# A change to a kernel

A Trainium2 kernel in Tile. Each change is traced through the code before it is run; then its result is given, and at the end why.

## The inputs

From the reference program:

~~~python
D_MODEL = 2048
BATCH = 1
SEQ = 256
DEPTH = 2
GRID_W = 64
HEAD_DIM = 128
NA_HEADS = D_MODEL // HEAD_DIM
NA_WIN_ROWS = 8
NA_WIN_COLS = 16
DIL_GROUPS = ((128, 1), (512, 4), (2048, 16))
DIL_HEADS = 8
ROPE_THETA = 500000.0
ROPE_DIM = HEAD_DIM // 4
D_FF = 4 * D_MODEL
N_MIXERS = 2
BLOCK_Q = 128
EPS = 1e-6
NEG = -1e30
kernel_name = "hybrid_natten_dilated_encoder"
_drawn_inputs = setup_inputs
def setup_inputs(seed: int = 0) -> dict:
    key = jax.random.key(seed)
    ks = jax.random.split(key, 16)
    f32 = jnp.float32
    G = len(DIL_GROUPS)
    def w(k, shape, fan_in):
        return jax.random.normal(k, shape, f32) * (fan_in ** -0.5)
    def gain(k):
        return 1.0 + 0.02 * jax.random.normal(k, (D_MODEL,), f32)
    return {
        "x": jax.random.normal(ks[0], (BATCH, SEQ, D_MODEL), f32),
        "na_norm": gain(ks[1]),
        "na_wqkv": w(ks[2], (D_MODEL, 3 * NA_HEADS * HEAD_DIM), D_MODEL),
        "na_rpb": 0.1 * jax.random.normal(ks[3], (NA_HEADS, 2 * NA_WIN_ROWS - 1, 2 * NA_WIN_COLS - 1), f32),
        "na_wo": w(ks[4], (NA_HEADS * HEAD_DIM, D_MODEL), NA_HEADS * HEAD_DIM),
        "ffn0_norm": gain(ks[5]),
        "ffn0_w1": w(ks[6], (D_MODEL, D_FF), D_MODEL),
        "ffn0_w2": w(ks[7], (D_FF, D_MODEL), D_FF),
        "dil_norm": gain(ks[8]),
        "dil_wqkv": w(ks[9], (D_MODEL, G * 3 * DIL_HEADS * HEAD_DIM), D_MODEL),
        "dil_wo": w(ks[10], (DIL_HEADS * HEAD_DIM, D_MODEL), DIL_HEADS * HEAD_DIM),
        "ffn1_norm": gain(ks[11]),
        "ffn1_w1": w(ks[12], (D_MODEL, D_FF), D_MODEL),
        "ffn1_w2": w(ks[13], (D_FF, D_MODEL), D_FF),
        "final_norm": gain(ks[14]),
    }
def setup_inputs(seed=0):
    import zlib
    import numpy as np
    out = dict(_drawn_inputs(seed))
    spreads = {}
    factors = {'na_norm': 7.214,
     'na_rpb': 2.717,
     'ffn0_norm': 2.935,
     'dil_norm': 8.0,
     'ffn1_norm': 12.824,
     'final_norm': 7.816}
    for name, (base, spread) in spreads.items():
        noise = np.random.default_rng([zlib.crc32(name.encode()), seed]).standard_normal(out[name].shape)
        drawn = base * np.exp(spread * noise) if base else spread * noise
        out[name] = __import__('jax').numpy.asarray(drawn.astype(out[name].dtype))
    for name, factor in factors.items():
        out[name] = (out[name] * factor).astype(out[name].dtype)
    return out
~~~

## The kernel

This version passes the check below. Parts that the changes do not touch are left out, as marked.

~~~python
from contextlib import ExitStack
import concourse.bass as bass
import concourse.tile as tile
from concourse import mybir
from concourse.masks import make_identity
from concourse._compat import with_exitstack
F32 = mybir.dt.float32
F32R = mybir.dt.float32r
AF = mybir.ActivationFunctionType
ALU = mybir.AluOpType
AX = mybir.AxisListType
P = 128
T = 256
D = 2048
KT = D // P
NB = D // 512
HD = 128
DFF = 8192
EPS = 1e-6
SCALE = HD ** -0.5
GRID_W = 64
ROWS = T // GRID_W
RPB = 15 * 31
class Step:
    def __init__(self, kind, loads, quarters):
        self.kind = kind
        self.loads = loads
        self.quarters = quarters
        self.evac = []
        self.after = [[] for _ in range(4)]
        self.tasks = [[] for _ in range(4)]
        self.post = []
        self.hi, self.lo = [None] * 7, [None] * 7
@with_exitstack
def tile_encoder(ctx: ExitStack, tc: tile.TileContext, ins, out):
    nc = tc.nc
    const = ctx.enter_context(tc.tile_pool(name="const", bufs=1))
    xpool = ctx.enter_context(tc.tile_pool(name="xpool", bufs=4))
    opool = ctx.enter_context(tc.tile_pool(name="opool", bufs=4))
    wpool = ctx.enter_context(tc.tile_pool(name="wpool", bufs=3))
    hlpool = ctx.enter_context(tc.tile_pool(name="hlpool", bufs=4))
    small = ctx.enter_context(tc.tile_pool(name="small", bufs=4))
    psum = ctx.enter_context(tc.tile_pool(name="psum", bufs=1, space=bass.MemoryType.PSUM))
    ctx.enter_context(tc.manual_schedule())
    small.tile([P, 8], F32, name="half_line", tag="half_line", bufs=1)
    x = const.tile([P, 2, D], F32, name="x")
    ident = const.tile([P, P], F32, name="ident")
    make_identity(nc, ident)
    warm = const.tile([P, 1], F32, name="warm")
    nc.vector.memset(warm, 1.0)
    nc.scalar.sqrt(warm, warm)
    gT = const.tile([P, 4, KT], F32, name="gT")
    namask = const.tile([P, GRID_W], F32, name="namask")
    banks = psum.tile([P, 8, 512], F32, name="banks")
    class Part:
        pool = guard = None
        def begin(self, name):
            self.end()
            self.name = name
            self.guard = tc.tile_pool(name=name, bufs=1, reuse_waits="tile")
            self.pool = self.guard.__enter__()
        def end(self):
            if self.guard is not None:
                self.guard.__exit__(None, None, None)
                self.guard = None
    part = Part()
    part.begin("attention")
    def scratch(shape, name):
        if part.name[0] == "f":
            return part.pool.tile(shape, F32, name=name, tag="t", bufs=2)
        return part.pool.tile(shape, F32, name=name, tag="p", bufs=5)
    class Banks:
        pair, single = 2, 1
        spare, order = [], None
        def acc(self):
            self.pair, self.order = (self.pair + 1) % 3, None
            return banks[:, 2 * self.pair:2 * self.pair + 2, :]
        def misc(self):
            if steps[now["i"]].kind == "a":
                self.single = 1 - self.single
                n = 6 + self.single
            else:
                n = self.spare.pop(0)
            return banks[:, n, :].rearrange("p (a t) -> p a t", t=T)
# ... lines 85 to 87 left out
    steps = []
    def load(i):
        if i >= len(steps):
            return
        s = steps[i]
        s.w = wpool.tile([P, 4, 512], F32, name="w", tag="w")
        if i:
            for src, lo, hi in s.loads:
                nc.sync.dma_start(s.w[:, lo:hi, :], src)
    def load_half(i, u):
        nc.sync.dma_start(steps[i].w[:, 2 * u:2 * u + 2, :], steps[i].loads[0][0][:, 2 * u:2 * u + 2, :])
    def subtract(engine, out, a, b):
        engine.tensor_tensor(out=out, in0=a, in1=b, op=ALU.subtract)
    def add(engine, out, a, b):
        engine.tensor_tensor(out=out, in0=a, in1=b, op=ALU.add)
    def two_parts(s, u):
        hi = hlpool.tile([P, 2, 512], F32R, name="wh", tag="wh")
        lo = hlpool.tile([P, 2, 512], F32R, name="wl", tag="wl")
        for a in range(2):
            s.hi[2 * u + a], s.lo[2 * u + a] = hi[:, a, :], lo[:, a, :]
        return hi, lo
    def prep(i, n):
# ... lines 110 to 112 left out
        if s.kind == "x":
            prep_x(s, n)
        elif n in (1, 3):
            u = n // 2
            if s.kind == "s":
# ... lines 118 to 120 left out
            if i == 0:
                for a in range(2):
                    split(hi[:, a], lo[:, a], part[:, a])
            else:
                split(hi, lo, part)
    def prep_x(s, n):
        w = s.w
        if n == 0:
            t = s.sums = part.pool.tile([P, 3, 512], F32, name="sums", tag="sums", bufs=1)
            add(nc.vector, t[:, 0:2, :], w[:, 1:3, :], w[:, 0, :].unsqueeze(1).to_broadcast([P, 2, 512]))
            add(nc.vector, t[:, 2, :], t[:, 1, :], w[:, 1, :])
            add(nc.vector, w[:, 0, :], t[:, 2, :], w[:, 3, :])
        elif n == 1:
            hi, lo = two_parts(s, 1)
            split(hi, lo, w[:, 2:4, :])
            s.hs = part.pool.tile([P, 3, 512], F32R, name="hs", tag="hs", bufs=2)
            nc.scalar.copy(s.hs, s.sums)
        elif n == 2:
            ls = part.pool.tile([P, 3, 512], F32R, name="ls", tag="ls", bufs=2)
            subtract(nc.vector, ls, s.sums, s.hs.bitcast(F32))
            for a in range(3):
                s.hi[4 + a], s.lo[4 + a] = s.hs[:, a, :], ls[:, a, :]
        else:
            hi, lo = two_parts(s, 0)
            split(hi, lo, w[:, 0:2, :])
    def block(w, k, c):
        return w[k, c // 512].rearrange("p (a n) -> p a n", n=512)
    def split(dst_hi, dst_lo, src):
        nc.scalar.copy(dst_hi, src)
        nc.vector.tensor_tensor(out=dst_lo, in0=src, in1=dst_hi.bitcast(F32), op=ALU.subtract)
    def three(o, left, right, start, stop):
        nc.tensor.matmul(o, left[0], right[0], start=start, stop=False)
        nc.tensor.matmul(o, left[0], right[1], start=False, stop=False)
        nc.tensor.matmul(o, left[1], right[0], start=False, stop=stop)
    def gemm_cols(w, col, xT, nk, done):
        acc = {}
        made = []
        for k in range(nk):
            def quarter(s, n, k=k):
                if k == 0:
                    if s is steps[0]:
                        n = (0, 2, 1, 3)[n]
                    if n % 2 == 0:
                        acc[n // 2] = ps.acc()
                    js, parts = range(n // 2 * 2, n // 2 * 2 + 2), range(n % 2 * 2, n % 2 * 2 + 2)
                else:
                    js, parts = range(4), (n,)
                for j in js:
                    o = acc[j // 2][:, j % 2, :]
                    cs = slice(j * P, (j + 1) * P)
                    for a in parts:
                        xt = xT[k][:, a]
                        first = k == 0 and a == 0
                        last = k == nk - 1 and a == 3
                        nc.tensor.matmul(o, s.hi[a][:, cs], xt.rearrange("p h t -> p (h t)"),
                                         start=first, stop=False)
                        nc.tensor.matmul(o[:, :T], s.lo[a][:, cs], xt[:, 0, :],
                                         start=False, stop=last)
            s = Step("a", [(block(w, k, col), 0, 4)], quarter)
            steps.append(s)
            made.append(s)
        for j in range(2):
            def ev(j=j):
                b = part.pool.tile([P, 2, T], F32, name="b", tag="b", bufs=2)
                nc.scalar.copy(b, acc[j][:, :, T:])
                z = part.pool.tile([P, 2, T], F32, name="z", tag="z", bufs=2)
                nc.vector.tensor_tensor(out=z, in0=acc[j][:, :, :T], in1=b, op=ALU.add)
                acc[("z", j)] = z
            made[-1].evac.append(ev)
        made[-1].post.append(lambda: done([acc[("z", j)] for j in range(2)]))
        return made
    def products(o, s, xt, a, ts_, start, stop):
        xh, xl = xt[:, a, 0, ts_], xt[:, a, 1, ts_]
        three(o, (xh, xl), (s.hi[a], s.lo[a]), start, stop)
    def gemm_rows(w, col, xT, ks, acc, first_k, last_k):
        made = []
        for k in ks:
            def quarter(s, a, k=k):
                if k == first_k and a == 0:
                    pair = ps.acc()
                    for tb in range(2):
                        acc[tb] = pair[:, tb, :]
                for tb in range(2):
                    products(acc[tb], s, xT[k], a, slice(tb * P, (tb + 1) * P),
                             k == first_k and a == 0, k == last_k and a == 3)
            s = Step("a", [(block(w, k, col), 0, 4)], quarter)
            steps.append(s)
            made.append(s)
        return made
    def sum_banks():
        if ps.order is None:
            l = ps.pair
            a, b = (l + 1) % 3, (l + 2) % 3
            ps.order = [2 * a, 2 * a + 1, 2 * b, 2 * b + 1, 6, 7, 2 * l, 2 * l + 1]
        order, ps.order = ps.order, ps.order[4:] + ps.order[:4]
        ps.spare = order[4:]
        ps.taken = {q: order[n] for n, q in enumerate(("2", "4", "S", "3", "1", "6", "7", "5"))}
        return ps.taken
    QUARTERS = (0, 0), (1, 0), (1, 1), (0, 1)
    STD = {(0, 0): "2", (0, 1): "3", (1, 0): "4", (1, 1): "S"}
    def gemm_pair(w, cp, A, sums_of, order, finish, split_end=False, negated=False):
        made, q = [], {}
        first_x = [n for n, o in enumerate(order) if o[0] == "x"]
        touched = set()
        def left(pair, which):
            t, u = A[pair // 2], 2 * (pair % 2)
            if which in ("S2", "S3", "S4"):
                c = sums_of[pair]
                return [c[:, h, ("S3", "S2", "S4").index(which), :] for h in range(2)]
            a, ts_ = {"A11": (0, 0), "A12": (1, 0), "S1": (0, 1), "A21": (0, 1), "A22": (1, 1)}[which]
            return [t[:, u + a, h, ts_ * P:(ts_ + 1) * P] for h in range(2)]
        def product(bank, a, b, last):
            if not q:
                q.update({k: banks[:, n, :] for k, n in sum_banks().items()})
            three(q[bank], a, b, bank not in touched, last)
            touched.add(bank)
        X = (("1", "A11", 2), ("2", "A12", 3), ("6", "S2", 6), ("7", "S3", 4), ("4", "A22", 0), ("3", "S4", 1),
             ("5", "S1", 5))
        for n, (kind, pair) in enumerate(order):
            k, u = pair // 2, pair % 2
            loads = [(w[k, 2 * cp + c].rearrange("p (a n) -> p a n", n=512)[:, 2 * u:2 * u + 2, :],
                      2 - 2 * c, 4 - 2 * c) for c in (1, 0)]
            if kind == "x":
                def quarter(s, m, pair=pair, n=n):
                    for bank, a, b in X[2 * m:2 * m + 2]:
                        product(bank, left(pair, a), (s.hi[b], s.lo[b]), n == first_x[-1] and bank in "1567")
            else:
                def quarter(s, m, pair=pair, n=n):
                    tb, c = QUARTERS[m]
                    for kk in range(2):
                        b = 2 * (1 - c) + kk
                        a = (("A11", "A12"), ("A21", "A22"))[tb][kk]
                        product(STD[tb, c], left(pair, a), (s.hi[b], s.lo[b]), n == len(order) - 1 and kk == 1)
            s = Step(kind, loads, quarter)
            s.even = pair % 2 == 0
            steps.append(s)
            made.append(s)
        if split_end:
            ends = made[-2:]
            for e, s in enumerate(ends):
                def quarter(s, m, e=e):
                    tb, m = m // 2, m % 2
                    pair = order[len(order) - 2 + m][1]
                    for kk in range(2):
                        b = 2 * (1 - e) + kk
                        a = (("A11", "A12"), ("A21", "A22"))[tb][kk]
                        product(STD[tb, e], left(pair, a), (ends[m].hi[b], ends[m].lo[b]), m == 1 and kk == 1)
                s.quarters = quarter
        def begin(m):
            if m == 0:
                C = q["C"] = part.pool.tile([P, 4, 512], F32, name="C", tag="C")
                nc.scalar.copy(C[:, 0, :], q["1"])
                subtract(nc.vector, C[:, 1, :], q["6"], C[:, 0, :])
            elif m == 1:
                ab = (q["7"], q["C"][:, 1, :]) if negated else (q["C"][:, 1, :], q["7"])
                subtract(nc.vector, q["C"][:, 2, :], *ab)
            elif m == 2 and negated:
                C = q["C"]
                subtract(nc.vector, C[:, 3, :], q["5"], C[:, 2, :])
                add(nc.vector, C[:, 1, :], C[:, 1, :], q["5"])
            elif m == 2:
                add(nc.vector, q["C"][:, 1::2, :], q["C"][:, 1:3, :], q["5"].unsqueeze(1).to_broadcast([P, 2, 512]))
        s = made[first_x[-1] + 1]
        for m in range(3):
            s.after[0 if s is made[-1] else m].append(lambda m=m: begin(m))
        finish(made, q)
        return made
    def last_sum(q, tb, c, out):
        C, own = q["C"][:, 2 * tb + c, :], q[STD[tb, c]]
        if (tb, c) == (1, 0):
            subtract(nc.vector, out, own, C)
        else:
            add(nc.vector, out, C, own)
    class Norm:
        def __init__(self, n, perm, pairs=()):
            self.n, self.perm = n, perm
            self.pairs, self.sums = pairs, {}
            self.xT = [None] * NB
            self.ss = small.tile([P, 2, NB], F32, name="ss", tag="ss", bufs=2)
        def squares(self, c):
            for tb in range(2):
                junk = scratch([P, 512], "junk")
                nc.scalar.activation(junk, x[:, tb, c * 512:(c + 1) * 512], AF.Square,
                                     accum_out=self.ss[:, tb, c:c + 1])
        def transposes(self, c, half):
            self.tp = ps.misc()
            for a in range(2):
                kt = 4 * c + 2 * half + a
                for tb in range(2):
                    nc.tensor.transpose(self.tp[:, a, tb * P:(tb + 1) * P], x[:, tb, kt * P:(kt + 1) * P], ident)
        def parts(self, c, half):
            if half == 0:
                self.xT[c] = xpool.tile([P, 4, 2, T], F32R, name="xT", tag="xT")
            xT = self.xT[c]
            if 2 * c + half in self.pairs:
                raw = scratch([P, 2, T], "gx")
# ... lines 317 to 319 left out
                self.sums[2 * c + half] = part.pool.tile([P, 2, 3, P], F32R, name="xs", tag="xs", bufs=len(self.pairs))
                sums_and_parts(raw, xT, half, self.sums[2 * c + half])
                return
            for which, a in [(which, 2 * half + a) for which in ("hi", "lo") for a in range(2)]:
                src = self.tp[:, a % 2, :]
                hi, lo = xT[:, a, 0, :], xT[:, a, 1, :]
                if self.perm:
                    src = src.rearrange("p (j s r) -> p r s j", s=4, r=4)
# ... lines 328 to 330 left out
                if which == "hi":
                    nc.scalar.activation(hi, src, AF.Copy, scale=g)
                elif self.perm:
                    gx = scratch([P, T], "gx")
                    nc.vector.tensor_scalar(out=gx.rearrange("p (r s j) -> p r s j", s=4, r=4), in0=src,
                                            scalar1=g, scalar2=None, op0=ALU.mult)
                    nc.vector.tensor_tensor(out=xT[:, a, 1, :], in0=gx, in1=xT[:, a, 0, :].bitcast(F32),
                                            op=ALU.subtract)
                else:
                    nc.vector.scalar_tensor_tensor(out=lo, in0=src, scalar=g, in1=hi.bitcast(F32),
                                                   op0=ALU.mult, op1=ALU.subtract)
        def rstd(self):
            r = rsqrt_mean(self.ss)
            self.r = r
            self.rw = small.tile([P, 2, P], F32, name="rw", tag="rw", bufs=1)
            nc.vector.tensor_copy(self.rw, r.unsqueeze(2).to_broadcast([P, 2, P]))
        def rows(self):
            self.bc_ps = ps.misc()
            for tb in range(2):
                nc.tensor.matmul(self.bc_ps[:, 0, tb * P:(tb + 1) * P], self.rw[:, tb, :], ident,
                                 start=True, stop=True)
        def rows_out(self):
            self.bc = small.tile([P, T], F32, name="rbc", tag="rbc", bufs=1)
            src, dst = self.bc_ps[:, 0, :], self.bc
            if self.perm:
                src = src.rearrange("p (j s r) -> p r s j", s=4, r=4)
                dst = dst.rearrange("p (r s j) -> p r s j", s=4, r=4)
            nc.vector.tensor_copy(dst, src)
        def cols(self):
            self.r_ps = ps.misc()
            for tb in range(2):
                nc.tensor.matmul(self.r_ps[:, 0, 2 * tb:2 * tb + 2], self.bc[:, tb * P:(tb + 1) * P],
                                 ident[:, 0:2], start=True, stop=True)
        def cols_out(self):
            self.r = small.tile([P, 2], F32, name="rstd", tag="rstd", bufs=2)
            nc.vector.tensor_copy(self.r, self.r_ps[:, 0, 0:4].rearrange("p (t u) -> p t u", u=2)[:, :, 0])
    def sums_and_parts(raw, t, half, sums):
        c = scratch([P, 3, P], "c")
        a11, a21, a12, a22 = raw[:, 0, :P], raw[:, 0, P:], raw[:, 1, :P], raw[:, 1, P:]
        subtract(nc.vector, c[:, 0, :], a11, a21)
        subtract(nc.vector, a21, a21, a22)
        subtract(nc.vector, c[:, 1, :], a11, a21)
        subtract(nc.vector, c[:, 2, :], a12, c[:, 1, :])
        hi, lo = (t[:, 2 * half:2 * half + 2, h, :] for h in range(2))
        nc.scalar.copy(hi, raw)
        nc.scalar.copy(sums[:, 0], c)
        subtract(nc.vector, lo, raw, hi.bitcast(F32))
        subtract(nc.vector, sums[:, 1], c, sums[:, 0].bitcast(F32))
    def rsqrt_mean(ss):
        a = small.tile([P, 2], F32, name="ms", tag="ms", bufs=2)
        nc.vector.tensor_reduce(out=a, in_=ss, op=ALU.add, axis=AX.X)
        nc.vector.tensor_scalar(out=a, in0=a, scalar1=1.0 / D, scalar2=EPS, op0=ALU.mult, op1=ALU.add)
        r = small.tile([P, 2], F32, name="rstd", tag="rstd", bufs=2)
        nc.scalar.sqrt(r, a)
        nc.vector.reciprocal(r, r)
        u = small.tile([P, 2], F32, name="ru", tag="ru", bufs=2)
        nc.vector.tensor_tensor(out=u, in0=r, in1=r, op=ALU.mult)
        nc.vector.tensor_tensor(out=u, in0=u, in1=a, op=ALU.mult)
        nc.vector.tensor_scalar(out=u, in0=u, scalar1=-0.5, scalar2=1.5, op0=ALU.mult, op1=ALU.add)
        nc.vector.tensor_tensor(out=r, in0=r, in1=u, op=ALU.mult)
        return r
    def add_rows(made, col_block, acc, norm, chunk_done):
        cs = slice(col_block * 512, (col_block + 1) * 512)
        for tb in range(2):
            made[-1].evac.append(lambda tb=tb: nc.vector.tensor_tensor(
                out=x[:, tb, cs], in0=x[:, tb, cs], in1=acc[tb], op=ALU.add))
        if norm is not None:
            made[-1].post.append(lambda: norm().squares(col_block))
        if chunk_done is not None:
            chunk_done(made[-1], col_block)
    later = []
    late = []
    def run_late():
        if late:
            late.pop(0)()
    fin = []
    def at(i, pe=None, post=None, quarter=1):
        later.append((i, pe, post, quarter))
    later_after = []
    def at_after(i, n, f):
        later_after.append((i, n, f))
    def pending_norm(get, bc):
        def chunk_done(step, c, delay=0, late=0):
            i = steps.index(step)
            for half in range(2):
                at(i + 1 + delay, lambda half=half: get().transposes(c, half), lambda half=half: get().parts(c, half),
                   quarter=1 + half + late)
            if c == NB - 1:
                at(i, None, lambda: get().rstd())
                if bc:
                    at(i + 2, lambda: get().rows(), lambda: get().rows_out())
                if get().perm:
                    at(i + 3, lambda: get().cols(), lambda: get().cols_out())
# ... lines 424 to 428 left out
    def split_v(acc, r):
        hi = part.pool.tile([P, 2, 512], F32R, name="v", tag="mid", bufs=9)
        lo = part.pool.tile([P, 2, 512], F32R, name="v", tag="mid", bufs=9)
        for tb in range(2):
            nc.scalar.activation(hi[:, tb, :], acc[tb], AF.Copy, scale=r[:, tb:tb + 1])
        for tb in range(2):
            nc.vector.scalar_tensor_tensor(out=lo[:, tb, :], in0=acc[tb], scalar=r[:, tb:tb + 1],
                                           in1=hi[:, tb, :].bitcast(F32), op0=ALU.mult, op1=ALU.subtract)
        return hi, lo
    class NaHeads:
        def __init__(self, c):
            self.c = c
        def load_bias(self, h):
            if h == 0:
                pool, tag = ((opool, "o"), (part.pool, "bias"))[self.c % 2]
                self.bias = pool.tile([P, 4, 6, GRID_W], F32, name="bias", tag=tag)
            for e in range(2):
                nc.sync.dma_start(self.bias[e * GRID_W:(e + 1) * GRID_W, h],
                                  bass.AP(rpb.tensor, (self.c * 4 + h) * RPB + (5 - e) * 31 - 48,
                                          [[1, GRID_W], [31, 6], [1, GRID_W]]))
        def mask_bias(self):
            v = self.bias.rearrange("p h o c -> p (h o) c")
            nc.vector.tensor_tensor(out=v, in0=v, in1=namask.unsqueeze(1).to_broadcast([P, 24, GRID_W]),
                                    op=ALU.add)
        def qk(self, which):
            t = [part.pool.tile([P, 4, T], F32R, name="qk", tag="mid", bufs=9) for _ in range(2)]
            setattr(self, which, t)
            scale = SCALE if which == "q" else 1.0
            def done(zs):
                for z in zs:
                    nc.vector.scalar_tensor_tensor(
                        out=z, in0=z, scalar=scale, in1=n0.bc.unsqueeze(1).to_broadcast([P, 2, T]),
                        op0=ALU.mult, op1=ALU.mult)
                for j, z in enumerate(zs):
                    split(t[0][:, 2 * j:2 * j + 2, :], t[1][:, 2 * j:2 * j + 2, :], z)
            return done
        def v_out(self, acc):
            self.v = split_v(acc, n0.r)
        def s1_pe(self, h):
            s = ps.misc()
            self.s = s
            for tb in range(2):
                three(s[:, tb, :], [q[:, h, tb * P:(tb + 1) * P] for q in self.q],
                      [k[:, h, :] for k in self.k], True, True)
        def s1_post(self, h):
            p = part.pool.tile([P, 2, T], F32, name="p", tag="p", bufs=5)
            for tb in range(2):
                nc.vector.tensor_tensor(out=p[:, tb, :].rearrange("p (r c) -> p r c", c=GRID_W),
                                        in0=self.s[:, tb, :].rearrange("p (r c) -> p r c", c=GRID_W),
                                        in1=self.bias[:, h, 2 - 2 * tb:6 - 2 * tb, ::-1], op=ALU.add)
            softmax(p)
            setattr(self, f"p{h}", p)
        def s2_pe(self, h):
            pt = ps.misc()
            self.pt = pt
            p = getattr(self, f"p{h}")
            for kt in range(2):
                for tb in range(2):
                    nc.tensor.transpose(pt[:, kt, tb * P:(tb + 1) * P], p[:, tb, kt * P:(kt + 1) * P], ident)
        def s2_post(self, h):
            t = [part.pool.tile([P, 2, T], F32R, name="pT", tag="p", bufs=5) for _ in range(2)]
            split(t[0], t[1], self.pt)
            setattr(self, f"pT{h}", t)
        def s3_pe(self, h):
            o = ps.misc()
            self.o = o
            pT = getattr(self, f"pT{h}")
            for kt in range(2):
                three(o[:, 0, :], [v[:, kt, h * P:(h + 1) * P] for v in self.v], [t[:, kt, :] for t in pT],
                      kt == 0, kt == 1)
        def s3_post(self, h):
            if na_oT[self.c] is None:
                na_oT[self.c] = opool.tile([P, 4, 2, T], F32R, name="oT", tag="o")
            t = na_oT[self.c]
            split(t[:, h, 0, :], t[:, h, 1, :], self.o[:, 0, :])
    def softmax(p):
        m = small.tile([P, 2], F32, name="m", tag="m")
        nc.vector.tensor_reduce(out=m, in_=p, op=ALU.max, axis=AX.X, negate=True)
        z = small.tile([P, 2], F32, name="sum", tag="sum")
        for tb in range(2):
            nc.scalar.activation(p[:, tb, :], p[:, tb, :], AF.Exp, bias=m[:, tb:tb + 1],
                                 accum_out=z[:, tb:tb + 1])
        nc.vector.reciprocal(z, z)
        for tb in range(2):
            nc.vector.tensor_scalar(out=p[:, tb, :], in0=p[:, tb, :], scalar1=z[:, tb:tb + 1], scalar2=None,
                                    op0=ALU.mult)
    wqkv = ins["na_wqkv"]
    NA_TASKS = ("s1", 0), ("s1", 1), ("s2", 0), ("s1", 2), ("s3", 0), ("s2", 1), ("s1", 3), ("s3", 1), \
        ("s2", 2), ("s3", 2), ("s2", 3), ("s3", 3)
    for c in range(4):
        H = NaHeads(c)
        H.done = {}
        for n, which in enumerate("qk"):
            made = gemm_cols(wqkv, n * D + c * 512, n0.xT, 4, lambda zs, H=H, which=which: H.done[which](zs))
            made[-1].evac.insert(0, lambda H=H, which=which: H.done.__setitem__(which, H.qk(which)))
        i = steps.index(made[0])
        for h in range(4):
            at(i + h - (2 if c else 1), None, lambda H=H, h=h: H.load_bias(h))
        acc = {}
        made = gemm_rows(wqkv, 2 * D + c * 512, n0.xT, range(4), acc, 0, 3)
        made[-1].evac.append(lambda H=H, acc=acc: H.v_out(acc))
        i = steps.index(made[0])
        at(i, None, H.mask_bias)
        for n, (task, h) in enumerate(NA_TASKS):
            at(i + 1 + n, lambda H=H, h=h, task=task: getattr(H, task + "_pe")(h),
               lambda H=H, h=h, task=task: getattr(H, task + "_post")(h))
    def out_rows(w, xT, nk, norm, chunk_done, order):
        accs = [{} for _ in range(NB)]
        for c, k in order:
            made = gemm_rows(w, c * 512, xT, [k], accs[c], 0, nk - 1)
            if k == nk - 1:
                add_rows(made, c, accs[c], norm, chunk_done)
    def begin_norm(n, perm, pairs=()):
        norms[n] = Norm(n, perm, pairs)
        return pending_norm(lambda: norms[n], n == 2)
    FF_PAIRS = (2, 4, 6)
    def ff_order(pairs, order=range(8)):
        return [("x" if k in pairs else "s", k) for k in order]
    parts = {len(steps) + 9: "feed-forward"}
    out_rows(ins["na_wo"], na_oT, 4, lambda: norms[1], begin_norm(1, False, FF_PAIRS),
             [(c, k) for c in range(3) for k in range(3)] + [(c, 3) for c in range(3)] + [(3, k) for k in range(4)])
    def ffn(norm, w1, w2, next_norm, next_done):
        for g in range(4):
            last = g == 3
            pairs2 = (3, 5) if last else (2, 3, 5, 6)
            hT, sums = [None] * 4, {}
            def hidden(made, q, cp, hT=hT, sums=sums, pairs2=pairs2, last=last):
                i = steps.index(made[-1]) + 1
                def squared_relu(tb, n):
                    c = q["C"][:, 2 * tb + n, :]
                    nc.scalar.activation(c, c, AF.Relu, scale=norm.r[:, tb:tb + 1])
                    nc.scalar.activation(c, c, AF.Square)
                for m, (tb, n) in enumerate(QUARTERS):
                    made[-1].after[m].append(lambda tb=tb, n=n: last_sum(q, tb, n, q["C"][:, 2 * tb + n, :]))
                    at_after(i, m, lambda tb=tb, n=n: squared_relu(tb, n))
                for r in range(4):
                    held = {}
                    def pe(r=r, held=held):
                        held["t"] = t = ps.misc()
                        for a in range(2):
                            f = 2 * r + a
                            for tb in range(2):
                                nc.tensor.transpose(t[:, a, tb * P:(tb + 1) * P],
                                                    q["C"][:, 2 * tb + f // 4, f % 4 * P:(f % 4 + 1) * P], ident)
                    def post(r=r, held=held):
                        c, half, pair = 2 * cp + r // 2, r % 2, 4 * cp + r
                        if half == 0:
                            hT[c] = opool.tile([P, 4, 2, T], F32R, name="hT", tag="o")
                        if pair in pairs2:
                            raw = part.pool.tile([P, 2, T], F32, name="h", tag="h", bufs=2)
                            nc.scalar.copy(raw, held["t"])
                            def parts_of(c=c, half=half, raw=raw, pair=pair):
                                sums[pair] = part.pool.tile([P, 2, 3, P], F32R, name="hs", tag="hsum", bufs=4)
                                sums_and_parts(raw, hT[c], half, sums[pair])
                            steps[i + (2 + r if cp else 2 * r - 1)].after[1].append(parts_of)
                        else:
                            to = hT[c][:, 2 * half:2 * half + 2]
                            split(to[:, :, 0, :], to[:, :, 1, :], held["t"])
                    at(i + 1, pe, post, quarter=r)
            for cp in range(2):
                gemm_pair(w1, 2 * g + cp, norm.xT, norm.sums, ff_order(FF_PAIRS), lambda made, q, cp=cp: hidden(made, q, cp))
            w2g = w2[4 * g:4 * (g + 1)]
            def to(cp, tb, c):
                return x[:, tb, cp * 1024 + c * 512:cp * 1024 + (c + 1) * 512]
            def residual(made, q, cp, parted, last=last):
                def put(tb, c):
                    add(nc.vector, to(cp, tb, c), to(cp, tb, c), q[STD[tb, c]])
                def early(n):
                    o = x[:, n, cp * 1024:(cp + 1) * 1024]
                    add(nc.vector, o, o, q["C"][:, 2 * n:2 * n + 2, :].rearrange("p a n -> p (a n)"))
                def bring():
                    nc.gpsimd.dma_start(x[:, :, cp * 1024:(cp + 1) * 1024],
                                        q["C"].rearrange("p (t a) n -> p t (a n)", t=2), accum_op=ALU.add)
                if not parted:
                    i = steps.index(made[-1])
                    if last:
                        for n in range(2):
                            made[-1].after[n].append(lambda n=n: early(n))
                    else:
                        at_after(i + 1, 1, bring)
                    for m, (tb, c) in enumerate(QUARTERS):
                        made[-1].after[m].append(lambda tb=tb, c=c: put(tb, c))
                    if last:
                        for c in (2 * cp, 2 * cp + 1):
                            made[-1].post.append(lambda c=c: next_norm().squares(c))
                            if next_done is not None:
                                next_done(made[-1], c, c % 2)
                    return
                for n in range(2):
                    made[-2 if next_done is not None else -3].evac.append(lambda n=n: early(n))
                for tb in range(2):
                    made[-2].after[1 + 2 * tb].append(lambda tb=tb: put(tb, 0))
                made[-2].post.append(lambda: next_norm().squares(NB - 2))
                if next_norm() in fin:
                    for tb in range(2):
                        made[-1].after[1 + 2 * tb].append(lambda tb=tb: fin[0].finish(tb, lambda: put(tb, 1)))
                    return
                for tb in range(2):
                    made[-1].after[1 + 2 * tb].append(lambda tb=tb: put(tb, 1))
                made[-1].post.append(lambda: next_norm().squares(NB - 1))
                made[-2].post.append(lambda: ps.spare.extend([ps.taken["2"], ps.taken["4"]]))
                next_done(made[-2], NB - 2, late=1)
                next_done(made[-1], NB - 1, late=1)
            for cp in range(2):
                parted = last and cp == 1
                order = range(8) if last or not cp else (0, 2, 3, 1, 5, 4, 6, 7)
                if parted:
                    order = ((0, 1, 2, 4, 3, 5, 6, 7), (0, 1, 3, 2, 5, 4, 6, 7))[next_done is None]
                gemm_pair(w2g, cp, hT, sums, ff_order(pairs2, order), lambda made, q, cp=cp, parted=parted: residual(made, q, cp, parted),
                          parted, negated=True)
    ffn(norms[1], ins["ffn0_w1"], ins["ffn0_w2"], lambda: norms[2], begin_norm(2, True))
    parts[len(steps)] = "attention"
    n2 = norms[2]
    dil_oT = [None] * 2
    rope = {}
    def load_rope():
        for name in ("rope_c", "rope_s"):
            rope[name] = part.pool.tile([32, T], F32, name=name)
            nc.scalar.dma_start(rope[name], ins[name])
    def make_rope():
        dm = part.pool.tile([P, 2, 512], F32, name="dmask", tag="mid", bufs=9)
        nc.scalar.dma_start(dm, ins["dmask"].rearrange("p (t k) -> p t k", t=2))
        rope["mask"] = dm
        for which, scale in (("q", SCALE), ("k", 1.0)):
            a = part.pool.tile([P, T], F32, name="ra", tag="ra" + which)
            b = part.pool.tile([32, T], F32, name="rb", tag="rb" + which)
            nc.vector.tensor_scalar(out=a, in0=n2.bc, scalar1=scale, scalar2=None, op0=ALU.mult)
            nc.vector.tensor_tensor(out=b, in0=a[:32], in1=rope["rope_s"], op=ALU.mult)
            nc.vector.tensor_tensor(out=a[:32], in0=a[:32], in1=rope["rope_c"], op=ALU.mult)
            rope[which] = (a, b)
    SWAP = [(i + 16) % 32 for i in range(32)]
    class DilHeads:
        def __init__(self, hh):
            self.hh = hh
            self.q, self.k, self.v, self.sc = {}, {}, {}, {}
        def qk(self, which, g):
            dt = F32R if g == 0 else F32
            t = [part.pool.tile([P, 4, T], dt, name="qk", tag="mid", bufs=9) for _ in range(2 if g == 0 else 1)]
            getattr(self, which)[g] = t
            a, b = rope[which]
            def turn(j, z):
                o = z if g == 0 else t[0][:, 2 * j:2 * j + 2, :]
                sh = part.pool.tile([32, 2, T], F32, name="sh", tag="p", bufs=5)
                nc.vector.stream_shuffle(sh, z[:32], SWAP)
                nc.vector.tensor_tensor(out=sh, in0=sh, in1=b.unsqueeze(1).to_broadcast([32, 2, T]), op=ALU.mult)
                nc.vector.tensor_tensor(out=o, in0=z, in1=a.unsqueeze(1).to_broadcast([P, 2, T]), op=ALU.mult)
                nc.vector.tensor_tensor(out=o[:32], in0=o[:32], in1=sh, op=ALU.add)
            def parts(j, z):
                if g == 0:
                    split(t[0][:, 2 * j:2 * j + 2, :], t[1][:, 2 * j:2 * j + 2, :], z)
            def done(zs):
                late.append(lambda: turn(0, zs[0]))
                late.append(lambda: [turn(1, zs[1]), parts(0, zs[0])])
                late.append(lambda: parts(1, zs[1]))
            return done
        def v_out(self, g, acc):
            if g == 0:
                self.v[g] = split_v(acc, n2.r)
                return
            t = part.pool.tile([P, 2, 512], F32, name="v", tag="mid", bufs=9)
            self.v[g] = t
            for tb in range(2):
                nc.scalar.activation(t[:, tb, :], acc[tb], AF.Copy, scale=n2.r[:, tb:tb + 1])
        def s1_pe(self, h, g):
            s = ps.misc()
            self.s = s
            n = T if g == 0 else P
            for tb in range(2):
                blk = slice(tb * P, (tb + 1) * P)
                keys = slice(0, T) if g == 0 else blk
                q, k = [t[:, h, blk] for t in self.q[g]], [t[:, h, keys] for t in self.k[g]]
                if g == 0:
                    three(s[:, tb, :], q, k, True, True)
                else:
                    nc.tensor.matmul(s[:, tb, :n], q[0], k[0], start=True, stop=True)
        def s1_post(self, h, g):
            if h % 2 == 0 and g == 0:
                self.sc[h // 2] = opool.tile([P, 2, 2, 512], F32, name="sc", tag="o")
            p = self.sc[h // 2][:, h % 2]
            ks = (slice(0, 256), slice(256, 384), slice(384, 512))[g]
            n = T if g == 0 else P
            nc.vector.tensor_tensor(out=p[:, :, ks], in0=self.s[:, :, :n], in1=rope["mask"][:, :, ks], op=ALU.add)
            if g == 2:
                softmax(p)
        def s2_pe(self, h):
            p = self.sc[h // 2][:, h % 2]
            self.pt = [ps.misc() for _ in range(2)]
            for tb in range(2):
                blk = slice(tb * P, (tb + 1) * P)
                for kt in range(2):
                    nc.tensor.transpose(self.pt[0][:, kt, blk], p[:, tb, kt * P:(kt + 1) * P], ident)
                for g in (1, 2):
                    nc.tensor.transpose(self.pt[1][:, g - 1, blk], p[:, tb, (g + 1) * P:(g + 2) * P], ident)
        def s2_post(self, h):
            pT = part.pool.tile([P, 4, T], F32R, name="dpT", tag="mid", bufs=9)
            hi, lo = pT[:, 0:2, :], pT[:, 2:4, :]
            t = part.pool.tile([P, 2, T], F32, name="dpTd", tag="p", bufs=5)
            split(hi, lo, self.pt[0])
            nc.scalar.copy(t, self.pt[1])
            setattr(self, f"pT{h}", (hi, lo, t))
        def s3_pe(self, h):
            o = ps.misc()
            self.o = o
            hi, lo, pT = getattr(self, f"pT{h}")
            hs = slice(h * P, (h + 1) * P)
            for kt in range(2):
                three(o[:, 0, :], [v[:, kt, hs] for v in self.v[0]], [hi[:, kt, :], lo[:, kt, :]], kt == 0, False)
            for g in (1, 2):
                for tb in range(2):
                    blk = slice(tb * P, (tb + 1) * P)
                    nc.tensor.matmul(o[:, 0, blk], self.v[g][:, tb, hs], pT[:, g - 1, blk], start=False,
                                     stop=(g == 2 and tb == 1))
        def s3_post(self, h):
            if dil_oT[self.hh] is None:
                dil_oT[self.hh] = opool.tile([P, 4, 2, T], F32R, name="oT", tag="o")
            t = dil_oT[self.hh]
            src = self.o[:, 0, :].rearrange("p (r s j) -> p j s r", r=4, s=4)
            hi = t[:, h, 0, :].rearrange("p (j s r) -> p j s r", r=4, s=4)
            lo = t[:, h, 1, :].rearrange("p (j s r) -> p j s r", r=4, s=4)
            nc.scalar.copy(hi, src)
            nc.vector.tensor_tensor(out=lo, in0=src, in1=hi.bitcast(F32), op=ALU.subtract)
    wd = ins["dil_wqkv"]
    at(len(steps), None, load_rope)
    at(len(steps) + 2, None, make_rope)
    for hh in range(2):
        H = DilHeads(hh)
# ... lines 755 to 776 left out
    class Final:
        perm = False
        def __init__(self):
            self.ss = small.tile([P, 2, NB], F32, name="ss", tag="ss", bufs=2)
            self.part = small.tile([P, 2], F32, name="part", tag="part", bufs=1)
            self.o_v = out.rearrange("(t p) d -> p t d", p=P)
        def load(self):
            self.g = xpool.tile([P, D], F32, name="gf", tag="xT")
            nc.scalar.dma_start(self.g, ins["final_norm"].to_broadcast([P, D]))
        def halve(self):
            nc.vector.tensor_scalar(out=self.g, in0=self.g, scalar1=-0.5, scalar2=None, op0=ALU.mult)
        def square(self, c, tb):
            cs = slice(c * 512, (c + 1) * 512)
            junk = scratch([P, 512], "junk")
            nc.scalar.activation(junk, x[:, tb, cs], AF.Square, accum_out=self.ss[:, tb, c:c + 1])
        def times_gain(self, c, tb):
            cs = slice(c * 512, (c + 1) * 512)
            nc.vector.tensor_tensor(out=x[:, tb, cs], in0=x[:, tb, cs], in1=self.g[:, cs], op=ALU.mult)
        def squares(self, c):
            for tb in range(2):
                self.square(c, tb)
                self.times_gain(c, tb)
            if c == NB - 2:
                nc.vector.tensor_reduce(out=self.part, in_=self.ss[:, :, :NB - 1], op=ALU.add, axis=AX.X)
                nc.vector.tensor_scalar(out=self.part, in0=self.part, scalar1=1.0 / D, scalar2=EPS,
                                        op0=ALU.mult, op1=ALU.add)
        def finish(self, tb, put):
            put()
            self.square(NB - 1, tb)
            ms = small.tile([P, 1], F32, name="fms", tag="fms", bufs=2)
            nc.vector.tensor_scalar(out=ms, in0=self.ss[:, tb, NB - 1:], scalar1=1.0 / D,
                                    scalar2=self.part[:, tb:tb + 1], op0=ALU.mult, op1=ALU.add)
            r = small.tile([P, 1], F32, name="fr", tag="fr", bufs=2)
            nc.scalar.sqrt(r, ms)
            nc.vector.reciprocal(r, r)
            u = small.tile([P, 1], F32, name="fu", tag="fu", bufs=2)
# ... lines 813 to 836 left out
    def load_x(begin, end):
        nc.sync.dma_start(x[:, :, begin:end], x_in[:, :, begin:end])
# ... lines 839 to 859 left out
        steps[(0, 1, 1, 2)[c]].post.append(lambda c=c: n0.squares(c))
# ... lines 861 to 898 left out
_WEIGHTS = ["na_wqkv", "na_wo", "ffn0_w1", "ffn0_w2", "dil_wqkv", "dil_wo", "ffn1_w1", "ffn1_w2"]
# ... lines 900 to 925 left out
def kernel(**inputs):
# ... lines 927 to 929 left out
    data = {}
# ... lines 931 to 934 left out
        data[name] = np.ascontiguousarray(w).reshape(k, n, P, 2048)
# ... lines 936 to 942 left out
    ins = {
        name: nc.dram_tensor(f"in_{name}_dram", a.shape, mybir.dt.from_np(a.dtype), kind="ExternalInput").ap()
        for name, a in data.items()
    }
    out = nc.dram_tensor("out_0_dram", (T, D), F32, kind="ExternalOutput").ap()
# ... lines 948 to 952 left out
~~~

## The check

Each version is built for the chip and then run in the instruction-level simulator with its race detector on. The run must end, and the outputs must be finite and agree with the reference within bounds. A version can fail by a data race, a semaphore race, a deadlock, NaN or inf, wrong values, a read of memory that it has not written, or a refusal by the build. The simulator fills memory that was never written with NaN and refuses most reads of bytes that still belong to an earlier tile. Tile gives a tile its slot at its first write; tiles of one tag take their slots in the order in which the code first writes them, while other ready work may be reordered; a deadlock over slots is found when the kernel is built.

## Change 1, to the kernel above

~~~diff
--- before.py
+++ after.py
@@ -163,19 +163,19 @@
                     if n % 2 == 0:
                         acc[n // 2] = ps.acc()
                     js, parts = range(n // 2 * 2, n // 2 * 2 + 2), range(n % 2 * 2, n % 2 * 2 + 2)
+                elif steps.index(s) < 3:
+                    js, parts = range(4), (n,)
                 else:
-                    js, parts = range(4), (n,)
+                    js, parts = (n,), range(4)
                 for j in js:
                     o = acc[j // 2][:, j % 2, :]
                     cs = slice(j * P, (j + 1) * P)
                     for a in parts:
-                        xt = xT[k][:, a]
-                        first = k == 0 and a == 0
-                        last = k == nk - 1 and a == 3
-                        nc.tensor.matmul(o, s.hi[a][:, cs], xt.rearrange("p h t -> p (h t)"),
-                                         start=first, stop=False)
-                        nc.tensor.matmul(o[:, :T], s.lo[a][:, cs], xt[:, 0, :],
-                                         start=False, stop=last)
+                        nc.tensor.matmul(o, s.hi[a][:, cs], xT[k][:, a].rearrange("p h t -> p (h t)"),
+                                         start=k == 0 and a == 0, stop=False)
+                    for a in parts:
+                        nc.tensor.matmul(o[:, :T], s.lo[a][:, cs], xT[k][:, a, 0, :],
+                                         start=False, stop=k == nk - 1 and a == 3)
             s = Step("a", [(block(w, k, col), 0, 4)], quarter)
             steps.append(s)
             made.append(s)
@@ -218,7 +218,7 @@
         return ps.taken
     QUARTERS = (0, 0), (1, 0), (1, 1), (0, 1)
     STD = {(0, 0): "2", (0, 1): "3", (1, 0): "4", (1, 1): "S"}
-    def gemm_pair(w, cp, A, sums_of, order, finish, split_end=False, negated=False):
+    def gemm_pair(w, cp, A, sums_of, order, finish, split_end=False):
         made, q = [], {}
         first_x = [n for n, o in enumerate(order) if o[0] == "x"]
         touched = set()
@@ -272,12 +272,7 @@
                 nc.scalar.copy(C[:, 0, :], q["1"])
                 subtract(nc.vector, C[:, 1, :], q["6"], C[:, 0, :])
             elif m == 1:
-                ab = (q["7"], q["C"][:, 1, :]) if negated else (q["C"][:, 1, :], q["7"])
-                subtract(nc.vector, q["C"][:, 2, :], *ab)
-            elif m == 2 and negated:
-                C = q["C"]
-                subtract(nc.vector, C[:, 3, :], q["5"], C[:, 2, :])
-                add(nc.vector, C[:, 1, :], C[:, 1, :], q["5"])
+                subtract(nc.vector, q["C"][:, 2, :], q["C"][:, 1, :], q["7"])
             elif m == 2:
                 add(nc.vector, q["C"][:, 1::2, :], q["C"][:, 1:3, :], q["5"].unsqueeze(1).to_broadcast([P, 2, 512]))
         s = made[first_x[-1] + 1]
@@ -550,7 +545,7 @@
     def ffn(norm, w1, w2, next_norm, next_done):
         for g in range(4):
             last = g == 3
-            pairs2 = (3, 5) if last else (2, 3, 5, 6)
+            pairs2 = (3, 5) if last else (2, 3, 5)
             hT, sums = [None] * 4, {}
             def hidden(made, q, cp, hT=hT, sums=sums, pairs2=pairs2, last=last):
                 i = steps.index(made[-1]) + 1
@@ -578,9 +573,9 @@
                             raw = part.pool.tile([P, 2, T], F32, name="h", tag="h", bufs=2)
                             nc.scalar.copy(raw, held["t"])
                             def parts_of(c=c, half=half, raw=raw, pair=pair):
-                                sums[pair] = part.pool.tile([P, 2, 3, P], F32R, name="hs", tag="hsum", bufs=4)
+                                sums[pair] = part.pool.tile([P, 2, 3, P], F32R, name="hs", tag="hsum", bufs=3)
                                 sums_and_parts(raw, hT[c], half, sums[pair])
-                            steps[i + (2 + r if cp else 2 * r - 1)].after[1].append(parts_of)
+                            steps[i + (3 if cp else 2 * r - 1)].after[1].append(parts_of)
                         else:
                             to = hT[c][:, 2 * half:2 * half + 2]
                             split(to[:, :, 0, :], to[:, :, 1, :], held["t"])
@@ -594,18 +589,20 @@
                 def put(tb, c):
                     add(nc.vector, to(cp, tb, c), to(cp, tb, c), q[STD[tb, c]])
                 def early(n):
-                    o = x[:, n, cp * 1024:(cp + 1) * 1024]
-                    add(nc.vector, o, o, q["C"][:, 2 * n:2 * n + 2, :].rearrange("p a n -> p (a n)"))
-                def bring():
-                    nc.gpsimd.dma_start(x[:, :, cp * 1024:(cp + 1) * 1024],
-                                        q["C"].rearrange("p (t a) n -> p t (a n)", t=2), accum_op=ALU.add)
+                    C = q["C"]
+                    if n == 0:
+                        o = x[:, 0, cp * 1024:(cp + 1) * 1024]
+                        add(nc.vector, o, o, C[:, 0:2, :].rearrange("p a n -> p (a n)"))
+                    else:
+                        subtract(nc.vector, to(cp, 1, 0), to(cp, 1, 0), C[:, 2, :])
+                        add(nc.vector, to(cp, 1, 1), to(cp, 1, 1), C[:, 3, :])
                 if not parted:
                     i = steps.index(made[-1])
-                    if last:
-                        for n in range(2):
+                    for n in range(2):
+                        if last:
                             made[-1].after[n].append(lambda n=n: early(n))
-                    else:
-                        at_after(i + 1, 1, bring)
+                        else:
+                            at_after(i + 4 + 2 * n, 1, lambda n=n: early(n))
                     for m, (tb, c) in enumerate(QUARTERS):
                         made[-1].after[m].append(lambda tb=tb, c=c: put(tb, c))
                     if last:
@@ -631,11 +628,11 @@
                 next_done(made[-1], NB - 1, late=1)
             for cp in range(2):
                 parted = last and cp == 1
-                order = range(8) if last or not cp else (0, 2, 3, 1, 5, 4, 6, 7)
+                order = range(8) if last else (0, 1, 2, 4, 3, 6, 5, 7)
                 if parted:
                     order = ((0, 1, 2, 4, 3, 5, 6, 7), (0, 1, 3, 2, 5, 4, 6, 7))[next_done is None]
                 gemm_pair(w2g, cp, hT, sums, ff_order(pairs2, order), lambda made, q, cp=cp, parted=parted: residual(made, q, cp, parted),
-                          parted, negated=True)
+                          parted)
     ffn(norms[1], ins["ffn0_w1"], ins["ffn0_w2"], lambda: norms[2], begin_norm(2, True))
     parts[len(steps)] = "attention"
     n2 = norms[2]
~~~

### Trace

1. Hunks in order.
 a. `gemm_cols.quarter`: for k > 0 and step index ≥ 3, the loop becomes one column block with four parts. All hi matmuls of a block now precede its lo matmuls. Touches `acc` banks, `s.hi/lo`, `xT[k]`.
 b. `gemm_pair`: `negated` goes. `begin(1)` and `begin(2)` use one form. Touches tile `C`, banks "5" and "7".
 c. `pairs2` becomes (2, 3, 5) for g < 3. Tag `hsum` goes from 4 to 3 bufs, and the `parts_of` index for cp=1 becomes `i + 3`.
 d. `early` splits by sign. `bring` (gpsimd accumulate DMA) goes, and `early(n)` runs at `i + 4 + 2n`.
 e. w2 order for g < 3 becomes (0,1,2,4,3,6,5,7) for both cp. The `negated=True` argument goes.

2. Accumulation flags in hunk a. Is a bank opened twice or read before its start? `acc[j // 2][:, j % 2, :]` is one whole 512-word bank per j. For k=0, quarter 0: block j=0, parts (0,1): hi a=0 with start, hi a=1, lo a=0, lo a=1 on columns :256. Quarter 1 takes parts (2,3) with start False. The start matmul covers all 512 columns (`p (h t)`, 2×256), so its bits cover both halves before any lo matmul adds. For k=1..3 start is never set. At k=3 stop falls on lo a=3, the last matmul of the block. The Trainium skill says start clears bits over the whole bank and the written quadrants. One start per bank therefore leaves the sum intact.

3. Coverage in hunk a. Old k > 0: quarter n does four blocks with part n. New: quarter n does block n with parts 0..3. Both cover 16 (j, a) pairs. For k=1, block 2 uses `acc[1]`, which was allocated at k=0 by n=2. In step 0 the permutation 0,2,1,3 allocates `acc[0]` then `acc[1]` before their second halves. Evacuation is in `made[-1].evac`, after all quarters. Nothing is lost.

4. Operand readiness in hunk a: quarter 0 of step 3 now reads `s.hi[3]` and all four parts of `xT[3]`. Are they written by then? For weights, `gemm_pair` shows quarter 0 already reading `s.hi[2]` and `s.hi[3]` (b = 2, 3), and the k=0 path reads parts 2, 3 of a later step in quarter 1. `hlpool` has 4 `wh` slots, two per step, which holds the current step and the next. The caller of `prep` is left out. For `xT[3]`, the schedule of n0's transposes is left out too. The printed sign is that `n0.squares` for chunk 3 is in `steps[2].post`, and the guard `steps.index(s) < 3` keeps the old order for steps 1 and 2. From step 4 on, n0's Q/K/V passes reuse a complete `xT`. For n0's passes this place stays unproved for step 3 only; no printed line contradicts it.

5. The `C` algebra. Old negated form: C1 = q6−q1, C2 = q7−C1, C3 = q5−C2 = q5+C1−q7, C1 += q5. New: C2 = C1−q7, which is the negative of the old; the single add writes C1 = C1+q5 and C3 = C2+q5 = C1_old−q7+q5. So C0, C1 and C3 are equal and C2 has flipped sign. Does each consumer follow? `last_sum` for (1,0) does own − C2; w1 never passed negated, so it is unchanged. For w2, `early(0)` adds C0 and C1 to row block 0; `early(1)` subtracts C2 from `to(cp,1,0)` and adds C3 to `to(cp,1,1)`. C index 2·tb+c gives 2 and 3 there. The parted branch calls the same `early`, so it carries the flip as well.

6. The shared add: output `C[:, 1::2, :]` is rows 1 and 3, input `C[:, 1:3, :]` is rows 1 and 2. Row 1 is written onto itself. Row 3 is not an input, and row 2 is not an output. There is one PSUM operand (q5 broadcast) and one SBUF operand, within the one-PSUM-input rule of the Trainium skill's PSUM page. fp32 with a PSUM input runs in no 2-port mode, so the overlap hazard of that mode does not arise.

7. Order (0,1,2,4,3,6,5,7) with x pairs 2, 3, 5: kinds are s s x s x s x s. `first_x` = [2, 4, 6], so `made[7]` is both the successor and `made[-1]`, and begins 0, 1, 2 all go into `after[0]`. The finish callback appends the puts afterwards. Closing flags: banks 1, 5, 6, 7 stop at n=6; banks 2, 4, S, 3 stop at n=7, kk=1. Bank S is opened by the s step at n=0. Every bank has a start by `touched`.

8. Spare banks. In w2 cp=0 the hidden transposes run at `i + 1`, quarters 0..3, popping the four spare banks. Those become "1","6","7","5", whose first product is at position 2. The old order for cp=0 also had its first x at 2. For cp=1 and g < 3 no transposes are queued. The next pair's standard banks are the old 1, 6, 7, 5, read in `after[0]` of `made[7]`, before the next step.

9. Are sums ready for each x? Take cp=0, i = first step of w1 cp=1: pair 2 at i+3, pair 3 at i+5, both before w2 starts at i+8. For cp=1, i = first w2 step: pair 5 has r=1, old index i+2+1 = i+3, new i+3, identical. It is needed at position 6 (first at position 5, in cp=0, when g=3). Pair 6 is now "s": its hi/lo come from `split` in the post of i+1 and are read at position 5. Pair 4 is written at i+1 and read at position 3.

10. `hsum` with 3 bufs: g makes 2, 3, 5, all live through w2 cp=1. The fourth tile is g+1's pair 2 (pair 3 when g+1 is 3), written in w1 cp=1 at its fourth step (the sixth for pair 3), more than eight steps after the last reader. So no wait runs backwards. g=3 makes two. `h` has 2 bufs: raws for pairs 2 and 3 are drained at i+3 and i+5, and pair 5's raw comes at i+9.

11. `C` has one slot. For w2 cp=0 with last step i, the early calls are at i+4 and i+6; the next `C` is first written at i+8 in `after[0]` of w2 cp=1. For w2 cp=1 the next is w1 cp=0 of g+1, whose x pairs are 2, 4, 6, so its `C` also starts at i+8. At g=3, w2 cp=0 writes `C` in `made[6]`; the w1 transposes read the earlier one at position 1. Each reader comes first, so the slot rotates without a cycle.

12. `x` ordering after `bring` goes: all additions to `x` are now VectorE tile operations that Tile orders. g=2's cp=1 early calls fall in w1 cp=0 of g=3, before `next_norm().squares` in g=3. At g=3 `begin(2)` is in `made[6].after[2]` and `early(0)` in `made[7].after[0]`. Parted, next_done given: x at positions 4 and 5, begins in `made[6]`, early in `made[-2].evac`. Parted, final: x at 2 and 4, begins in `made[5]`, early in `made[-3].evac`. Both follow the begins.

13. Weighing: the sign flip is matched at every consumer, slots and banks rotate forward, and pool use shrinks. The riskiest new access is step 3 reading all of `xT[3]` in quarter 0, guarded by `elif steps.index(s) < 3`, with its producer schedule left out. Next is the later read of `C`, closed by i+6 against i+8. The forecast is a pass.

Verdict before the run: it passes the check (chance of passing: 88 in 100).

### Result

The version passed the check. It also gave the right result on a Trainium2 chip.

## Why change 1 passed

A near version read memory that it had not written, or went out of bounds:

~~~text
RuntimeError: Attempt to read data for sbuf tensor hT_4288 (id: 656) accessed memory that's potentially conflicting with
  - oT_2833 (line 501, id: 428)
~~~

From that version to this one (the hunks that bear on the fault; 4 others are left out):

~~~diff
--- before.py
+++ after.py
@@ -551,5 +546,5 @@
         for g in range(4):
             last = g == 3
-            pairs2 = (3, 5) if last else (2, 3, 5, 6)
+            pairs2 = (3, 5) if last else (2, 3, 5)
             hT, sums = [None] * 4, {}
             def hidden(made, q, cp, hT=hT, sums=sums, pairs2=pairs2, last=last):
@@ -579,7 +574,7 @@
                             nc.scalar.copy(raw, held["t"])
                             def parts_of(c=c, half=half, raw=raw, pair=pair):
-                                sums[pair] = part.pool.tile([P, 2, 3, P], F32R, name="hs", tag="hsum", bufs=4)
+                                sums[pair] = part.pool.tile([P, 2, 3, P], F32R, name="hs", tag="hsum", bufs=3)
                                 sums_and_parts(raw, hT[c], half, sums[pair])
-                            steps[i + (4 * r - 1 if cp else 2 * r - 1)].after[1].append(parts_of)
+                            steps[i + (3 if cp else 2 * r - 1)].after[1].append(parts_of)
                         else:
                             to = hT[c][:, 2 * half:2 * half + 2]
@@ -632,10 +629,9 @@
             for cp in range(2):
                 parted = last and cp == 1
-                order = range(8) if last else ((0, 1, 2, 4, 3, 6, 5, 7), (0, 2, 3, 1, 5, 4, 6, 7))[cp]
-                now_pairs = pairs2 if cp or last else pairs2[:3]
+                order = range(8) if last else (0, 1, 2, 4, 3, 6, 5, 7)
                 if parted:
                     order = ((0, 1, 2, 4, 3, 5, 6, 7), (0, 1, 3, 2, 5, 4, 6, 7))[next_done is None]
-                gemm_pair(w2g, cp, hT, sums, ff_order(now_pairs, order), lambda made, q, cp=cp, parted=parted: residual(made, q, cp, parted),
-                          parted, negated=True)
+                gemm_pair(w2g, cp, hT, sums, ff_order(pairs2, order), lambda made, q, cp=cp, parted=parted: residual(made, q, cp, parted),
+                          parted)
     ffn(norms[1], ins["ffn0_w1"], ins["ffn0_w2"], lambda: norms[2], begin_norm(2, True))
     parts[len(steps)] = "attention"
~~~

The place where the near version broke is pair 6 of `w2` when g < 3. The order `(0, 1, 2, 4, 3, 6, 5, 7)` reads pair 6 as an "s" step at position 5. With `pairs2` at `(2, 3, 5)`, pair 6 takes the `else` branch. Its `split` into `hT[3]`, first half, then runs in the post work queued at position 1, four steps before the read.

The near version kept 6 in `pairs2`, so the writes of pair 6's hi and lo parts and of its sums were deferred to `parts_of` at `i + 4 * r - 1`. For r = 2 that is position 7. Its `now_pairs = pairs2 if cp or last else pairs2[:3]` still made pair 6 a standard step in cp = 0, read at position 5.

The tile was allocated and pair 7 had filled only its second half, so the first half still held older bytes. The message says just this: a read of an `hT` tile conflicting with `oT`, an earlier tile of `opool` tag "o". It names no pair; the step indices point to pair 6, and the group is likely g = 0, where `hT[3]` follows an attention `oT`.

The deciding rule, a tile's bytes must be written before they are read, comes from the message. Pair 5 keeps index 3 in both versions, ahead of its read at position 6.

The trace in hindsight. The forecast was right. Step 9 decided it: "Pair 6 is now "s"", split in the post of i+1 and read at position 5. That is the spot where the near version broke. Step 4 left `xT[3]` and the weight parts in quarter 0 of step 3 open because the caller of `prep` and the schedule of n0's transposes are left out; the passing run settles that doubt in the simulator, and the chip's right result agrees. Step 12's placing of `evac` after the `after` lists also rests on left-out lines. Step 13 ranked step 3 as the riskiest access, while the near run failed at the hidden-pair timing that step 9 checks. In the passing version pair 6 has four steps to spare, more than pair 4 (written at position 1, read at position 3) or pair 5 (3 and 6).

To carry over. When a change moves a block between deferred and immediate preparation, or reorders its readers, compare for each block the step that writes its parts with the earliest step that reads them, in every pass that reads it, including as a standard operand.
